# A change to a kernel

A Trainium2 kernel in raw Bass. Each change is traced through the code before it is run; then its result is given, and at the end why.

## The inputs

From the reference program:

~~~python
D_MODEL = 1024
BATCH = 1
SEQ = 256
DEPTH = 1
N_META = 16
CONV_CH = D_MODEL
CONV_WIDTH = 31
RET_HEADS = 4
RET_DK = 256
RET_DV = 512
RET_CHUNK = 128
ROPE_BASE = 10000.0
COLS_CONV = 2 * CONV_CH
COLS_Q = RET_HEADS * RET_DK
COLS_K = RET_HEADS * RET_DK
COLS_V = RET_HEADS * RET_DV
COLS_G = RET_HEADS * RET_DV
COLS_GATE = 2 * D_MODEL
PROJ_COLS = COLS_CONV + COLS_Q + COLS_K + COLS_V + COLS_G + COLS_GATE
N_EXPERTS = 32
TOP_K = 4
D_EXPERT = D_MODEL
SWIGLU_LIMIT = 7.0
SWIGLU_ALPHA = 1.702
EXPERT_BLOCK = 128
EPS = 1e-5
kernel_name = "hybrid_conv_retention_moe_block"
_drawn_inputs = setup_inputs
def setup_inputs(seed: int = 0) -> dict:
    key = jax.random.key(seed)
    ks = jax.random.split(key, 24)
    f32 = jnp.float32
    nrm = lambda k, shape, scale: jax.random.normal(k, shape, f32) * scale
    gain = lambda k, shape: 1.0 + 0.02 * jax.random.normal(k, shape, f32)
    return {
        "x": jax.random.normal(ks[0], (BATCH, SEQ, D_MODEL), f32),
        "meta_tokens": nrm(ks[1], (N_META, D_MODEL), 1.0),
        "norm_mix_w": gain(ks[2], (DEPTH, D_MODEL)),
        "w_in": nrm(ks[3], (DEPTH, D_MODEL, PROJ_COLS), D_MODEL ** -0.5),
        "conv_dw_w": nrm(ks[4], (DEPTH, CONV_WIDTH, CONV_CH), CONV_WIDTH ** -0.5),
        "conv_dw_b": nrm(ks[5], (DEPTH, CONV_CH), 0.02),
        "conv_ln_w": gain(ks[6], (DEPTH, CONV_CH)),
        "conv_ln_b": nrm(ks[7], (DEPTH, CONV_CH), 0.02),
        "w_conv_out": nrm(ks[8], (DEPTH, CONV_CH, D_MODEL), CONV_CH ** -0.5),
        "b_conv_out": nrm(ks[9], (DEPTH, D_MODEL), 0.02),
        "ret_gn_w": gain(ks[10], (DEPTH, RET_HEADS * RET_DV)),
        "w_ret_out": nrm(ks[11], (DEPTH, RET_HEADS * RET_DV, D_MODEL), (RET_HEADS * RET_DV) ** -0.5),
        "w_mix_out": nrm(ks[12], (DEPTH, D_MODEL, D_MODEL), D_MODEL ** -0.5),
        "norm_ffn_w": gain(ks[13], (DEPTH, D_MODEL)),
        "w_router": nrm(ks[14], (DEPTH, D_MODEL, N_EXPERTS), D_MODEL ** -0.5),
        "b_router": nrm(ks[15], (DEPTH, N_EXPERTS), 0.01),
        "w_gate_up": nrm(ks[16], (DEPTH, N_EXPERTS, D_MODEL, 2 * D_EXPERT), D_MODEL ** -0.5),
        "b_gate_up": nrm(ks[17], (DEPTH, N_EXPERTS, 2 * D_EXPERT), 0.02),
        "w_down": nrm(ks[18], (DEPTH, N_EXPERTS, D_EXPERT, D_MODEL), D_EXPERT ** -0.5),
        "b_down": nrm(ks[19], (DEPTH, N_EXPERTS, D_MODEL), 0.02),
        "norm_final_w": gain(ks[20], (D_MODEL,)),
    }
def setup_inputs(seed=0):
    import zlib
    import numpy as np
    out = dict(_drawn_inputs(seed))
    spreads = {}
    factors = {'b_gate_up': 5.497, 'b_down': 6.367, 'norm_final_w': 2.958}
    for name, (base, spread) in spreads.items():
        noise = np.random.default_rng([zlib.crc32(name.encode()), seed]).standard_normal(out[name].shape)
        drawn = base * np.exp(spread * noise) if base else spread * noise
        out[name] = __import__('jax').numpy.asarray(drawn.astype(out[name].dtype))
    for name, factor in factors.items():
        out[name] = (out[name] * factor).astype(out[name].dtype)
    return out
~~~

## The kernel

This version passes the check below. Parts that the changes do not touch are left out, as marked.

~~~python
from contextlib import ExitStack
import concourse.bass as bass
from concourse import mybir
F32 = mybir.dt.float32
I32 = mybir.dt.int32
U32 = mybir.dt.uint32
R32 = mybir.dt.float32r
BF16 = mybir.dt.bfloat16
ALU = mybir.AluOpType
ACT = mybir.ActivationFunctionType
AX_X = mybir.AxisListType.X
P = 128
D = 1024
KC = D // P
META = 16
REAL = 256
TT = REAL // P
# ... lines 18 to 23 left out
VC = DV // P
UNIT = 256
HID = 512
NE = 32
TOPK = 4
SLOTS = 64
MAXB = 48
LOADS = 12
AHEAD = 4
PLACES = 16
FIXED = 28
# ... lines 35 to 41 left out
TAP0, LNW, LNB, BCO, GNW, FNW = 0, 256, 264, 272, 280, 296
NPAR = 304
class Chain:
    def __init__(self, eng, sem):
        self.eng, self.sem, self.base, self.n = eng, sem, 0, 0
# ... lines 47 to 49 left out
    def wait(self, back=0):
# ... lines 51 to 57 left out
def build_block(nc, a, out):
    with ExitStack() as ctx:
        def sb(name, shape, dt=F32):
            return ctx.enter_context(nc.sbuf_tensor(name, shape, dt))
        def sem(name):
            return ctx.enter_context(nc.semaphore(name))
        pb = ctx.enter_context(nc.psum_tensor("pb", [P, 8, 512], F32))
        n_parts, n_rt, n_scratch = 2 * KC * TALL, 5 * VC * REAL, 11296
        late_w = sb("late_w", [P, n_parts + n_rt])
        parts = nc.alloc_sbuf_tensor_at("parts", [P, n_parts], R32, offset=nc.sbuf_base - 4 * (n_parts + n_rt))
        rT = late_w[:, n_parts:n_parts + n_rt].rearrange("p (a b) -> p a b", b=REAL)
        ylo = nc.alloc_sbuf_tensor_at("ylo", [P, 5 * VC, REAL], R32, offset=nc.sbuf_base - 4 * n_rt)
        hx = sb("hx", [P, TT, D])
        cv = sb("cv", [P, KC, REAL])
        cvlo = nc.alloc_sbuf_tensor_at("cvlo", [P, KC, REAL], R32, offset=nc.sbuf_base - 4 * KC * REAL)
        ubuf = sb("ubuf", [P, KC * (PADL + TALL)])
        work = sb("work", [P, n_scratch + 6 * KC * UNIT])
# ... lines 75 to 83 left out
        par = sb("par", [P, NPAR])
        ident = sb("ident", [P, P])
        ones = sb("ones", [P, P])
        before = sb("before", [P, P])
        iota_s = sb("iota_s", [P, SLOTS])
        iota_e = sb("iota_e", [P, NE])
        iota_b = sb("iota_b", [P, MAXB])
        mhalf = sb("mhalf", [P, 1])
# ... lines 92 to 98 stand in the diff
        off = sb("off", [P, MAXB])
        hw = sb("hw", [P, TT, D])
        yhi01 = nc.alloc_sbuf_tensor_at("yhi01", [P, 2 * VC, REAL], R32, offset=nc.sbuf_base - 4 * TT * D)
        hot1 = sb("hot1", [P, TT, SLOTS])
        slotc = sb("slotc", [P, TT])
# ... lines 104 to 115 left out
        xT = ubuf[:, 0:512].rearrange("p (k n) -> p k n", k=KC)
# ... lines 117 to 119 left out
        flat = work[:, 0:n_scratch]
        at = [0]
# ... lines 122 to 151 left out
        prow = dflat[:, 5 * D:5 * D + 384].rearrange("p (a b) -> p a b", a=3)
        junk1 = dflat[:, 5 * D + 384:6 * D + 384]
        sq = flat[:, 0:KC * REAL].rearrange("p (a b) -> p a b", a=KC)
        sga = flat[:, n_scratch - 2 * KC * REAL:n_scratch - KC * REAL].rearrange("p (a b) -> p a b", a=KC)
        sgb = flat[:, n_scratch - KC * REAL:n_scratch].rearrange("p (a b) -> p a b", a=KC)
# ... lines 157 to 162 stand in the diff
        sig = flat[0:SLOTS, 1280:1280 + HID]
        gates = flat[:, 1792:1792 + REAL]
        pick = flat[:, 2048:3072]
        act = pick[0:SLOTS, :].rearrange("p (s n) -> p s n", s=2)
        at[0] = 3072
        wr = tmp(KC, NE)
        brb, nblk, pend = tmp(NE), tmp(NE), tmp(NE)
# ... lines 170 to 183 stand in the diff
        cols = sem("cols")
        colse = sem("colse")
        a_full, b_full = sem("a_full"), sem("b_full")
        a_free, b_free = sem("a_free"), sem("b_free")
        sq_done, vr_done, pow_done, xn_done = (sem(n) for n in ("sq_done", "vr_done", "pow_done", "xn_done"))
# ... lines 189 to 203 left out
            sem(n) for n in ("xc_done", "lsq_done", "lnv_done", "lnp_done", "lnd_done", "lnx_done", "ln_done"))
        gb_done, merged = sem("gb_done"), sem("merged")
# ... lines 206 to 213 stand in the diff
        min_rdy, clip_rdy, sig_rdy, prod_rdy, act_rdy = (
            sem(n) for n in ("min_rdy", "clip_rdy", "sig_rdy", "prod_rdy", "act_rdy"))
        turned, at_rdy = sem("turned"), sem("at_rdy")
        down_done, y_rdy, scat_done = sem("down_done"), sem("y_rdy"), sem("scat_done")
# ... lines 218 to 224 stand in the diff
        w_ro = a["w_ret_out"][0].rearrange("(k p) n -> p k n", p=P)
        w_mo = a["w_mix_out"][0].rearrange("(k p) n -> p k n", p=P)
        w_gu, w_dn = a["w_gate_up"], a["w_down"]
        def expert_src(e, of, i):
            if isinstance(e, int):
                return of[e, i, :, :]
            return of[bass.ds(e, 1), i, :, :].rearrange("o p n -> p (o n)")
# ... lines 232 to 245 left out
        def place_at(n, count=1):
            if n < 4:
                return split_w[:, n * 2 * D:(n + count) * 2 * D]
            if n < 8:
                return late_w[:, (n - 4) * 2 * D:(n - 4 + count) * 2 * D]
            first = n_scratch - 4 * D + (n - 8) * 2 * D
            return work[:, first:first + count * 2 * D]
        block = ctx.enter_context(nc.Block())
        @block.sync
        def _(sp):
# ... lines 256 to 262 left out
            def four(i, e):
                b = (i - 1) // 3
# ... lines 265 to 270 stand in the diff
                sp.dma_start(place_at(AHEAD + n, 2), expert_src(e, of, i // 4)[:, i % 4 * 2 * D:(i % 4 + 2) * 2 * D]).then_inc(l_in[n // 2], 16)
            xr = a["x"][0].rearrange("(t p) n -> p t n", p=P)
            for t in range(TT):
                sp.dma_start(hx[:, t, :], xr[:, t, :]).then_inc(x_in[t], 16)
            sp.dma_start(hm[0:META, :], a["meta_tokens"]).then_inc(meta_in, 16)
            sp.dma_start(wmb, a["norm_mix_w"][0:1, :].to_broadcast([P, D])).then_inc(wmb_in, 16)
# ... lines 277 to 300 left out
            for q in range(3):
                sp.dma_start(brows[q * NE:(q + 1) * NE, 0:2 * D], a["b_gate_up"][0]).then_inc(bias_in, 16)
                sp.dma_start(brows[q * NE:(q + 1) * NE, 2 * D:3 * D], a["b_down"][0]).then_inc(bias_in, 16)
            for i in range(UC):
                load(LCONV + i, w_co, i)
            for n in range(UC):
                if n == 2:
                    sp.wait_ge(a_full, CONV0)
                    sp.wait_ge(b_full, CONV0)
                    four(1, 0)
                load(LMIX + n, w_mo, n)
            sp.wait_ge(a_full, 48)
            sp.wait_ge(b_full, 48)
# ... lines 314 to 335 stand in the diff
            rounds = sp.value_load(nblocks[0:1, 0:1], min_val=NE - 1 - FIXED, max_val=MAXB - 2 - FIXED)
            last = sp.value_load(nblocks[0:1, 1:2], min_val=NE - 1, max_val=MAXB - 2)
            def reload(b, n, e, of, j):
                sp.wait_ge(w_used, LOADS * b + (FIXED * LOADS - 2 * AHEAD + n + 2))
                later_pair(n, e, of, j)
            with sp.Fori(0, rounds) as b:
# ... lines 342 to 346 left out
                reload(b, 6, e1, w_gu, 2)
                reload(b, 8, e0, w_dn, 0)
                reload(b, 10, e0, w_dn, 2)
            el = sp.value_load(table[0:1, bass.ds(last + 1, 1)], min_val=0, max_val=NE - 1)
# ... lines 351 to 357 stand in the diff
                sp.dma_start(outr[:, t, :], osb[:, t, :]).then_inc(out_in, 16)
            sp.wait_ge(out_in, 16 * TT)
        @block.gpsimd
        def _(pool):
            pool.memset(ident[:, :], 0.0).then_inc(consts, 1)
            pool.memset(ones[:, :], 1.0).then_inc(consts, 1)
# ... lines 364 to 379 left out
            pool.memset(stat[:, 18:20], 0.0).then_inc(rope_done, 1)
# ... lines 381 to 405 left out
        def _(pe):
            def copyT(o, i, n):
                return pe.transpose(o, i, ident[0:n, 0:n])
            def keep_busy(n, bank):
                for _ in range(n):
                    pe.matmul(pb[:, bank, 0:P], ident[:, :], ident[:, :], start=True, stop=True, skip_group_check=True)
# ... lines 412 to 426 left out
            def split_project(n, odd, fill, bank, t0, free, full):
                pe.wait_ge(free, 2 * fill)
                for c in range(2):
                    pe.wait_ge(m_lo, n + c)
                    x = 2 * odd + c
                    for j in range(2):
                        for k in range(KC // 2):
                            wh, wl = (w[:, x, k * UNIT + j * P:k * UNIT + (j + 1) * P] for w in (whi, wlo))
                            first, last = c == 0 and k == 0, c == 1 and k == KC // 2 - 1
# ... lines 436 to 550 left out
            def turn_h2(t, half):
                pe.wait_ge(h2_done, 2 * t + half + 1)
# ... lines 553 to 555 left out
            def router(t, half):
                pe.wait_ge(x2e, 2 * t + half + 1)
# ... lines 558 to 560 left out
                if half:
                    ins.then_inc(lgt, 1)
            def gather_first(t, bank, half):
                pe.wait_ge(xf_rdy, t + 1)
# ... lines 565 to 571 stand in the diff
                if t:
                    pe.wait_ge(b_free, 50)
                for n in range(UC):
                    s, use = place(LMIX + n)
                    pe.wait_ge(landed[s], 16 * use)
                    for k in range(KC):
                        if t == 0 and n == 0 and k in (0, KC - 2):
                            pe.wait_ge(merged, KC if k else KC - 2)
                        if t and n == 3 and k == KC - 2:
                            pe.wait_ge(route, 1)
                            pe.matmul(pb[:, 0, 0:NE], before[:, :], mask[:, 0, :], start=True, stop=True,
                                      skip_group_check=True).then_inc(rank_done, 1)
                        ins = pe.matmul(pb[:, 2 * t + n // 2, n % 2 * UNIT:(n % 2 + 1) * UNIT], yret[:, k, t * P:(t + 1) * P],
                                        ring[:, s, k, :], start=(k == 0), stop=(k == KC - 1))
                    ins.then_inc(mix_done, 1)
# ... lines 587 to 589 left out
                    if t and n == 2:
                        turn_h2(1, 0)
                        pe.wait_ge(wr_rdy, 1)
                        router(0, 0)
                        router(0, 1)
            router(1, 0)
# ... lines 596 to 624 stand in the diff
                pe.wait_ge(e_in[0], 16)
                return place_at(n)
            def hidden(s, at, n0, sel, n=None, tokens=None):
                bank = 4 + s
                if n is not None:
                    pe.wait_ge(min_rdy, n)
                    pe.wait_ge(clip_rdy, n)
                if tokens is not None:
                    pe.wait_ge(xt_rdy, tokens)
                for i in range(4):
                    w = at(n0 + i).rearrange("p (k n) -> p k n", k=2)
                    for k in range(2):
                        for u in range(2):
                            ins = pe.matmul(pb[u * SLOTS:(u + 1) * SLOTS, bank, :], xT[:, 2 * i + k, :],
                                            w[:, k, u * HID:(u + 1) * HID], start=(i == 0 and k == 0),
                                            stop=False, skip_group_check=True)
                    if i < 3:
                        ins.then_inc(w_used, 1)
                pe.wait_ge(sel_rdy, sel)
                for u in range(2):
                    ins = pe.matmul(pb[u * SLOTS:(u + 1) * SLOTS, bank, :], pick_e[:, :],
                                    bias3[:, u * D + s * HID:u * D + (s + 1) * HID],
                                    start=False, stop=True, skip_group_check=True)
                ins.then_inc(w_used, 1)
# ... lines 649 to 657 left out
            def down(s, at, n0, i):
# ... lines 659 to 664 left out
                ins.then_inc(w_used, 1)
# ... lines 666 to 671 left out
            def turn_gates():
                for t in range(TT):
                    for c in range(2):
# ... lines 675 to 686 stand in the diff
            pe.matmul(pb[:, 0, NE:2 * NE], ones[:, :], mask[:, 0, :], start=True, stop=False, skip_group_check=True)
            pe.matmul(pb[:, 0, NE:2 * NE], ones[:, :], mask[:, 1, :], start=False, stop=True,
# ... lines 689 to 709 stand in the diff
                turn_gates()
                if more:
# ... lines 712 to 717 stand in the diff
                turn_act(1, 2 * b + 2)
                down(0, at, n0, 1)
# ... lines 720 to 740 stand in the diff
            sc.dma_start(prow[:, 0, :], rows[0][0:P, :]).then_inc(par_in, 16)
            sc.dma_start(prow[0:TAPS * KC - P, 1, :], rows[0][P:TAPS * KC, :]).then_inc(par_in, 16)
# ... lines 743 to 747 left out
            for t in range(3):
# ... lines 749 to 755 left out
                sc.activation(junk1[0:rows_, :], hm[0:META, :] if t == 2 else hx[:, t, :], ACT.Square,
                              accum_out=stat[0:rows_, t:t + 1]).then_inc(sq_done, 1)
            def bias_part(rows):
                sc.activation(bias3[rows, :], brows[rows, :], ACT.Copy).then_inc(b3_step, 1)
# ... lines 760 to 857 left out
            for u in range(RET0 + 2, RET0 + 2 * UC):
                if u == RET0 + 4:
                    sc.wait_ge(xc_done, 2)
                    sc.activation(sq, cv[:, :, :], ACT.Square).then_inc(lsq_done, 1)
                for c in range(2):
                    high(u, c)
            for k in range(KC):
                if k % (KC // 2) == 0:
                    sc.wait_ge(lnx_done, 1 + k // (KC // 2))
                sc.activation(cv[:, k, :], cv[:, k, :], ACT.Silu, scale=par[:, LNW + k:LNW + k + 1],
                              bias=par[:, LNB + k:LNB + k + 1]).then_inc(ln_done, 1)
            for c in range(2):
                part = slice(c * KC // 2, (c + 1) * KC // 2)
                sc.wait_ge(ln_done, (c + 1) * KC // 2)
                sc.activation(cvhi[:, part, :], cv[:, part, :], ACT.Copy).then_inc(cvhi_done, 1)
# ... lines 873 to 877 left out
            for i in (1, 2):
                sc.wait_ge(b3_step, 1 + i)
                bias_part(slice(i * NE, (i + 1) * NE))
            sc.wait_ge(b3_step, 5)
            bias_part(slice(2 * NE, 3 * NE))
            sc.wait_ge(h2_done, 2)
            sc.activation(junk2, hx[:, 0, :], ACT.Square, accum_out=stat[:, 0:1]).then_inc(sq_done, 1)
            def evacuate(t, half):
                sc.wait_ge(x2t, 2 * t + half + 1)
                sc.activation(xn2T[:, 4 * half:4 * half + 4, t * P:(t + 1) * P],
                              pb[:, 4 + 2 * t + half, :].rearrange("p (k n) -> p k n", n=P), ACT.Copy).then_inc(x2e, 1)
# ... lines 889 to 911 stand in the diff
                sc.wait_ge(min_rdy, n + 1)
                sc.activation(sig, hg, ACT.Sigmoid, scale=ALPHA).then_inc(sig_rdy, 1)
            def act_turned(s, n):
                sc.wait_ge(turned, n)
                sc.activation(actT[:, s, :, :], pb[:, 7, 0:4 * SLOTS].rearrange("p (c n) -> p c n", n=SLOTS),
                              ACT.Copy).then_inc(at_rdy, 1)
            def slot_gates(b):
                sc.wait_ge(ght_done, b + 1)
                sc.wait_ge(hotT_rdy, b + 1)
                sc.activation(gates, pb[:, 4, 0:REAL], ACT.Copy, accum_out=gslot).then_inc(gslot_rdy, 1)
            def weigh(b, used):
                sc.wait_ge(w_used, used)
                sc.wait_ge(scat_done, b + 1)
                sc.wait_ge(gslot_rdy, b + 1)
                sc.activation(ysb, pb[:, 6, :], ACT.Copy, scale=gslot).then_inc(y_rdy, 1)
            sigmoid(1)
            with sc.Fori(0, last) as b:
# ... lines 929 to 934 left out
                weigh(b, LOADS * b + 16)
            sigmoid(2 * last + 2)
            slot_gates(last)
# ... lines 938 to 945 stand in the diff
                              accum_out=stat[:, t:t + 1]).then_inc(sq_done, 1)
        @block.vector
        def _(dve):
            def variance(t, rows, n):
                dve.wait_ge(sq_done, n)
                dve.tensor_scalar(stat[0:rows, 3 + t:4 + t], stat[0:rows, t:t + 1], 1.0 / D, EPS, ALU.mult,
                                  ALU.add).then_inc(vr_done, 1)
            dve.memset(bias3[3 * NE:P, :], 0.0).then_inc(zeroed, 1)
            for c in (22, 23):
                dve.memset(stat[:, c:c + 1], 0.0).then_inc(b_free, 1)
# ... lines 956 to 958 left out
            for t in range(3):
                rows = META if t == 2 else P
                dve.wait_ge(pow_done, t + 1)
                dve.scalar_tensor_tensor(out=xn[0:rows, t, :], in0=hm[0:META, :] if t == 2 else hx[:, t, :],
                                         scalar=stat[0:rows, 6 + t:7 + t], in1=wmb[0:rows, :], op0=ALU.mult,
                                         op1=ALU.mult).then_inc(xn_done, 1)
            def low(u, c):
                dve.wait_ge(m_hi, 2 * u + c + 1)
                dve.tensor_tensor(wlo[:, 2 * (u % 2) + c, :], m_raw(u, c), whi[:, 2 * (u % 2) + c, :].bitcast(F32),
                                  ALU.subtract).then_inc(m_lo, 1)
# ... lines 969 to 1075 left out
            def y_low(h):
                dve.wait_ge(yhi_done, h + 1)
                part = slice((h + 1) * VC, (h + 2) * VC)
# ... lines 1079 to 1149 left out
            for c in range(2):
                m = pb[:, 5:6, 0:REAL].to_broadcast([P, KC // 2, REAL])
                part = cv[:, c * KC // 2:(c + 1) * KC // 2, :]
# ... lines 1153 to 1169 left out
            for c in range(2):
                part = cv[:, c * KC // 2:(c + 1) * KC // 2, :]
                dve.tensor_tensor(part, part, pb[:, 4:5, 0:REAL].to_broadcast([P, KC // 2, REAL]), ALU.mult).then_inc(lnx_done, 1)
            for c in range(2):
                part = slice(c * KC // 2, (c + 1) * KC // 2)
                dve.wait_ge(cvhi_done, c + 1)
                dve.tensor_tensor(cvlo[:, part, :], cv[:, part, :], cvhi[:, part, :].bitcast(F32), ALU.subtract).then_inc(cvlo_done, 1)
# ... lines 1177 to 1182 left out
            for i in range(UC):
# ... lines 1184 to 1188 left out
                for j in range(2):
                    c = 2 * i + j
                    dve.wait_ge(full, 2 * (f // 2) + 1 + j)
                    dve.scalar_tensor_tensor(out=sga[:, c, :], in0=pb[:, 2 * (f % 2) + j, 0:REAL], scalar=par[:, BCO + c:BCO + c + 1],
                                             in1=sga[:, c, :], op0=ALU.add, op1=ALU.mult).then_inc(free, 1)
                    dve.wait_ge(free, 2 * (f // 2 + 1) + 1 + j)
                    dve.tensor_tensor(yret[:, c, :], yret[:, c, :], sga[:, c, :], ALU.add).then_inc(merged, 1)
            dve.wait_ge(b3_step, 1)
            dve.tensor_tensor(brows, brows, bias3[0:3 * NE, :], ALU.subtract).then_inc(b3_step, 1)
            dve.wait_ge(b3_step, 4)
            dve.tensor_tensor(brows[2 * NE:3 * NE, :], brows[2 * NE:3 * NE, :], bias3[2 * NE:3 * NE, :],
                              ALU.subtract).then_inc(b3_step, 1)
            def residual(t, half):
# ... lines 1202 to 1210 stand in the diff
            rt = Chain(dve, route_step)
# ... lines 1212 to 1215 left out
            def choose(t):
                dve.wait_ge(lgt, t + 1)
                dve.wait_ge(pow_done, 4 + t)
                dve.scalar_tensor_tensor(out=lg[:, t, :], in0=pb[:, 4 + 2 * t, 0:NE], scalar=stat[:, 6 + t:7 + t],
                                         in1=brb[:, :], op0=ALU.mult, op1=ALU.add).then_inc(lgt_read, 1)
# ... lines 1221 to 1227 left out
                dve.tensor_reduce(mask[:, t, :], hot4[:, t].rearrange("p k e -> p e k"), AX_X, ALU.add).then_inc(route, 1)
                dve.wait_ge(route, t + 1)
            def settle(t):
                dve.wait_ge(rank_done, t + 1)
# ... lines 1232 to 1237 stand in the diff
            do(dve.tensor_copy(tabf[:, 0:NE], iota_b[:, 0:NE]))
            dve.wait_ge(rout_in, 32)
            weigh_router()
            residual(0, 0)
            residual(0, 1)
            variance(0, P, 4)
# ... lines 1244 to 1250 stand in the diff
            dve.wait_ge(half_done, 1)
            dve.wait_ge(sq_done, 6)
            dve.tensor_scalar(stat[:, 4:5], stat[:, 1:2], 1.0 / D, stat[:, 14:15], ALU.mult, ALU.add).then_inc(vr_done, 1)
# ... lines 1254 to 1256 left out
            def further_blocks():
                cnt = pb[:, 0, NE:2 * NE]
                n_more = MAXB - NE
                dve.wait_ge(rank_done, 3)
# ... lines 1261 to 1265 left out
                dve.tensor_scalar(nblocks[:, 1:2], pend[0:1, NE - 1:NE], float(NE - 1), None, ALU.add).then_inc(table_done, 1)
                dve.tensor_scalar(nblocks[:, 0:1], pend[0:1, NE - 1:NE], float(NE - 1 - FIXED), None, ALU.add).then_inc(table_done, 1)
# ... lines 1268 to 1277 left out
                do(dve.tensor_reduce(off[:, NE:MAXB], c3, AX_X, ALU.add))
                do(dve.tensor_tensor(off[:, NE:MAXB], iota_b[:, 0:n_more], off[:, NE:MAXB], ALU.subtract))
                do(dve.tensor_scalar(off[:, NE:MAXB], off[:, NE:MAXB], 1.0, float(SLOTS), ALU.add, ALU.mult))
                do(dve.memset(off[:, 0:NE], 0.0))
# ... lines 1282 to 1306 stand in the diff
                do(dve.tensor_scalar(gate4[:, t, :], gate4[:, t, :], stat[:, 12 + t:13 + t], None, ALU.mult))
                do(dve.tensor_tensor(hot4[:, t], hot4[:, t], gate4[:, t, :].rearrange("p (k o) -> p k o", o=1)
                                     .to_broadcast([P, TOPK, NE]), ALU.mult))
                do(dve.tensor_reduce(gdense[:, t, :], hot4[:, t].rearrange("p k e -> p e k"), AX_X, ALU.add))
            dve.wait_ge(table_done, 4)
            last = dve.value_load(nblocks[0:1, 1:2], min_val=NE - 1, max_val=MAXB - 2)
            def gate_rows(n, e):
                first = isinstance(e, int)
                for t in range(TT):
                    dve.tensor_scalar(gatehot[:, t, :], iota_s[:, :], slot[:, t, e:e + 1] if first else slotc[:, t:t + 1],
                                      gdense[:, t, e:e + 1] if first else gdense[:, t, bass.ds(e, 1)],
                                      ALU.is_equal, ALU.mult).then_inc(gh_rdy, 1)
                dve.wait_ge(gh_rdy, 2 * n + 2)
            def next_rows(n, e):
# ... lines 1321 to 1324 left out
                dve.tensor_scalar(slotc[:, :].rearrange("p (t o) -> p t o", o=1), here, ahead, None,
                                  ALU.subtract).then_inc(slot_step, 1)
# ... lines 1327 to 1330 left out
            def activate(s, n, used):
                dve.wait_ge(w_used, used)
# ... lines 1333 to 1338 left out
                dve.tensor_scalar(hu, pb[SLOTS:P, 4 + s, :], -LIMIT, LIMIT, ALU.max, ALU.min).then_inc(clip_rdy, 1)
                dve.wait_ge(sig_rdy, n)
                dve.tensor_tensor(sig, sig, hg, ALU.mult).then_inc(prod_rdy, 1)
                dve.wait_ge(clip_rdy, n + 1)
                dve.wait_ge(prod_rdy, n)
                dve.scalar_tensor_tensor(out=act[:, s, :], in0=hu, scalar=1.0, in1=sig, op0=ALU.add,
                                         op1=ALU.mult).then_inc(act_rdy, 1)
# ... lines 1346 to 1362 left out
            activate(1, 2 * last + 2, LOADS * last + 8)
            slots_hot(last)
            for t in range(TT):
                variance(t, P, 7 + t)
# ... lines 1367 to 1373 stand in the diff
         "b_gate_up", "w_down", "b_down", "norm_final_w"]
# ... lines 1375 to 1404 left out
~~~

## The check

Each version is built for the chip and then run in the instruction-level simulator with its race detector on. The run must end, and the outputs must be finite and agree with the reference within bounds. A version can fail by a data race, a semaphore race, a deadlock, NaN or inf, wrong values, a read of memory that it has not written, or a refusal by the build. The simulator fills memory that was never written with NaN and refuses most reads of bytes that still belong to an earlier tile. The race detector takes semaphore waits and drains, with what follows from them, as order. Queue order serves between TensorE's matmuls and transposes, except in the row-tile case below; on another engine it does not order a compute instruction's write after an earlier compute instruction's read, whatever the distance. It also counts as data races, when nothing orders them, two engines on one PSUM bank and 32-partition quadrant, reads included; two matmuls from different row tiles of one tiling mode into one bank and quadrant; and two Pool instructions in which different Q7 cores both read or both write the same 16 partitions, the cores being counted from each operand's start partition. A wait on an engine's compute instruction covers its earlier compute instructions. Most reads of SBUF or PSUM bytes last written under another tensor's name are refused, padding included.

## Change 1, to the kernel above

~~~diff
--- before.py
+++ after.py
@@ -92,7 +92,7 @@
         epsc = sb("epsc", [P, 1])
         stat = sb("stat", [P, 24])
         topi = sb("topi", [P, TT, 8], U32)
-        onehot = sb("onehot", [P, TT, SLOTS])
+        onehot = sb("onehot", [P, TT, SLOTS], BF16)
         table = sb("table", [1, MAXB + 1], I32)
         nblocks = sb("nblocks", [1, 2], I32)
         tabf = sb("tabf", [P, MAXB])
@@ -157,6 +157,7 @@
         rflat = late_w[:, n_parts:n_parts + n_rt]
         lnd = flat[:, KC * REAL:(KC + 1) * REAL].rearrange("p (t n) -> p t n", t=TT)
         brows = flat[0:3 * NE, 4096:4096 + 3 * D]
+        x3 = flat[:, 4096:4096 + 3 * D].bitcast(BF16).rearrange("p (q a b) -> p q a b", q=3, a=TT)
         gatehot = flat[:, 0:TT * SLOTS].rearrange("p (a b) -> p a b", a=TT)
         hg = flat[0:SLOTS, 256:256 + HID]
         hu = flat[0:SLOTS, 768:768 + HID]
@@ -170,14 +171,16 @@
         lg, mask, gdense, slot = (tmp(TT, NE) for _ in range(4))
         top, topf, gate4 = tmp(TT, 8), tmp(TT, TOPK), tmp(TT, TOPK)
         assert at[0] <= 4096
-        junk2 = rflat[:, 4096:5120]
+        junk2 = flat[:, 4096 + 2 * D:4096 + 3 * D]
+        rest = rflat[:, 4096:5120]
         xn2T = flat[:, 0:KC * REAL].rearrange("p (a b) -> p a b", a=KC)
         osb = rflat[:, KC * REAL:2 * KC * REAL].rearrange("p (a b) -> p a b", a=TT)
-        nwb = cv[:, :, :].rearrange("p a b -> p (a b)").rearrange("p (a b) -> p a b", a=2)
+        nwb = cv[:, :, :].rearrange("p a b -> p (a b)")[:, 0:D]
         x_in, meta_in, wmb_in = [sem(f"x_in{t}") for t in range(TT)], sem("meta_in"), sem("wmb_in")
         eid_in, par_in, bias_in, tab_in, rout_in, nwb_in = (sem(n) for n in ("eid_in", "par_in", "bias_in", "tab_in", "rout_in", "nwb_in"))
         landed = [sem(f"landed{s}") for s in range(6)]
         e_in = [sem(f"e_in{s}") for s in range(PLACES // 4)]
+        end_in = [sem(f"end_in{i}") for i in range(2)]
         l_in = [sem(f"l_in{s}") for s in range(LOADS // 2)]
         consts = sem("consts")
         masked = sem("masked")
@@ -206,8 +209,8 @@
         h2_done, x2t, x2e, lgt, route = sem("h2_done"), sem("x2t"), sem("x2e"), sem("lgt"), sem("route")
         shift_done, route_step = sem("shift_done"), sem("route_step")
         exp_done, rank_done, table_done = sem("exp_done"), sem("rank_done"), sem("table_done")
-        mix_done, hw_done, half_done, xf_rdy, first_done, wr_rdy = (
-            sem(n) for n in ("mix_done", "hw_done", "half_done", "xf_rdy", "first_done", "wr_rdy"))
+        mix_done, half_done, xf_rdy, first_done, wr_rdy = (
+            sem(n) for n in ("mix_done", "half_done", "xf_rdy", "first_done", "wr_rdy"))
         w_used = sem("w_used")
         lgt_read = sem("lgt_read")
         hid_done = sem("hid_done")
@@ -218,7 +221,7 @@
         ght_done, gslot_rdy, hotT_rdy = sem("ght_done"), sem("gslot_rdy"), sem("hotT_rdy")
         hot_rdy, gathered, xt_rdy = sem("hot_rdy"), sem("gathered"), sem("xt_rdy")
         gh_rdy, sel_rdy, sel_used, slot_step = sem("gh_rdy"), sem("sel_rdy"), sem("sel_used"), sem("slot_step")
-        zeroed, b3_step = sem("zeroed"), sem("b3_step")
+        zeroed, b3_step, x3_rdy, xr_rdy = sem("zeroed"), sem("b3_step"), sem("x3_rdy"), sem("xr_rdy")
         acc_done, fin, out_rdy, out_in = sem("acc_done"), sem("fin"), sem("out_rdy"), sem("out_in")
         w_in = a["w_in"][0].rearrange("(k p) n -> p k n", p=P)
         w_co = a["w_conv_out"][0].rearrange("(k p) n -> p k n", p=P)
@@ -265,6 +268,12 @@
                 of, q = ((w_dn, 0), (w_gu, 1), (w_gu, 0))[i % 3] if i else (w_gu, 0)
                 x = e + (b + 1 if i % 3 == 2 else b) if i else 0
                 sp.dma_start(place_at(4 * (i % 4), 4), expert_src(x, of, q)).then_inc(e_in[i % 4], 16)
+            def pair_of_four(i, e, half):
+                b = (i - 1) // 3
+                of, q = ((w_dn, 0), (w_gu, 1), (w_gu, 0))[i % 3]
+                x = e + (b + 1 if i % 3 == 2 else b)
+                sp.dma_start(place_at(4 * (i % 4) + 2 * half, 2),
+                             expert_src(x, of, q)[:, half * 4 * D:(half + 1) * 4 * D]).then_inc(e_in[i % 4], 16)
             def used(i):
                 return 4 * i + 4
             def later_pair(n, e, of, i):
@@ -314,22 +323,23 @@
             four(0, 0)
             sp.dma_start(wr, a["w_router"][0].rearrange("(k p) n -> p k n", p=P)).then_inc(rout_in, 16)
             sp.dma_start(brb, a["b_router"][0:1, :].to_broadcast([P, NE])).then_inc(rout_in, 16)
-            sp.dma_start(nwb[:, 0, :], a["norm_ffn_w"][0:1, :].to_broadcast([P, D])).then_inc(nwb_in, 16)
-            sp.dma_start(nwb[:, 1, :], a["norm_final_w"].rearrange("(o n) -> o n", o=1)[0:1, :]
+            sp.dma_start(nwb, a["norm_final_w"].rearrange("(o n) -> o n", o=1)[0:1, :]
                          .to_broadcast([P, D])).then_inc(nwb_in, 16)
             sp.wait_ge(merged, KC)
             four(2, 0)
             sp.wait_ge(mix_done, 8)
             four(3, 0)
             fours = 3 * FIXED + 1
-            trips = (fours - 5) // 12
-            sp.wait_ge(w_used, used(0))
-            four(4, 0)
+            trips = (fours - 8) // 12
+            for i in range(4, 8):
+                for half in range(2):
+                    sp.wait_ge(w_used, used(i - 4) - 2 + 2 * half)
+                    pair_of_four(i, 0, half)
             with sp.Fori(0, trips) as g:
-                for i in range(5, 17):
+                for i in range(8, 20):
                     sp.wait_ge(w_used, 4 * LOADS * g + used(i - 4))
                     four(i, 4 * g)
-            for i in range(5 + 12 * trips, fours):
+            for i in range(8 + 12 * trips, fours):
                 sp.wait_ge(w_used, used(i - 4))
                 four(i, 0)
             sp.wait_ge(table_done, 4)
@@ -351,7 +361,9 @@
             reload(rounds, 0, el, w_gu, 4)
             reload(rounds, 2, el, w_gu, 6)
             reload(rounds, 4, el, w_dn, 0)
-            reload(rounds, 6, el, w_dn, 2)
+            sp.wait_ge(w_used, LOADS * rounds + (FIXED * LOADS - 2 * AHEAD + 6 + 2))
+            for i in range(2):
+                sp.dma_start(place_at(AHEAD + 6 + i), expert_src(el, w_dn, 0)[:, (2 + i) * 2 * D:(3 + i) * 2 * D]).then_inc(end_in[i], 16)
             outr = out[0].rearrange("(t p) n -> p t n", p=P)
             for t in range(TT):
                 sp.wait_ge(out_rdy, t + 1)
@@ -565,7 +577,7 @@
                 pe.wait_ge(hot_rdy, t + 1)
                 for k in range(4 * half, 4 * half + 4):
                     ins = pe.matmul(pb[:, bank, k * SLOTS:(k + 1) * SLOTS], hw[:, t, k * P:(k + 1) * P], hot1[:, t, :],
-                                    start=True, stop=True)
+                                    start=(t == 0), stop=(t == 1), skip_group_check=True)
                 return ins
             pe.wait_ge(a_free, 50)
             for t in range(TT):
@@ -596,29 +608,36 @@
             turn_h2(1, 1)
             gather_first(0, 5, 0)
             router(1, 1)
-            gather_first(0, 5, 1).then_inc(first_done, 1)
+            gather_first(0, 7, 1)
             pe.matmul(pb[:, 1, 0:NE], ones[:, :], mask[:, 0, :], start=True, stop=False)
             keep_busy(3, 2)
             pe.wait_ge(route, 2)
             pe.matmul(pb[:, 1, 0:NE], before[:, :], mask[:, 1, :], start=False, stop=True).then_inc(rank_done, 1)
             keep_busy(2, 2)
-            gather_first(1, 3, 0).then_inc(first_done, 1)
+            gather_first(1, 5, 0).then_inc(first_done, 1)
             gather_first(1, 7, 1).then_inc(gathered, 1)
             def gather():
                 for k in range(KC):
-                    for t in range(TT):
-                        ins = pe.matmul(pb[:, 7, k * SLOTS:(k + 1) * SLOTS], hw[:, t, k * P:(k + 1) * P], onehot[:, t, :],
-                                        start=(t == 0), stop=(t == TT - 1))
+                    for n in range(3 * TT):
+                        ins = pe.matmul(pb[:, 7, k * SLOTS:(k + 1) * SLOTS], x3[:, n % 3, n // 3, k * P:(k + 1) * P],
+                                        onehot[:, n // 3, :], start=(n == 0), stop=(n == 3 * TT - 1))
                 ins.then_inc(gathered, 1)
             def fixed_unit(g, j):
                 def at(n):
                     i, part = 3 * j + 1 + n // 4, n % 4
-                    pe.wait_ge(e_in[i % 4], 48 * g + 16 * (i // 4 + 1))
+                    pe.wait_ge(e_in[i % 4], 48 * g + (16 * (i // 4 + 2) if i >= 4 else 16))
                     return place_at(4 * (i % 4) + part)
                 return at
             def later_unit(i):
                 def at(n):
                     pe.wait_ge(l_in[n // 2], 16 * i + 16)
+                    return place_at(AHEAD + n)
+                return at
+            def last_unit(i):
+                def at(n):
+                    if n < 6:
+                        return later_unit(i)(n)
+                    pe.wait_ge(end_in[n - 6], 16)
                     return place_at(AHEAD + n)
                 return at
             def first_unit(n):
@@ -675,12 +694,19 @@
                         ins = pe.matmul(pb[c * SLOTS:(c + 1) * SLOTS, 4, t * P:(t + 1) * P], gatehot[:, t, :], ident[:, :],
                                         start=True, stop=True, skip_group_check=True)
                 ins.then_inc(ght_done, 1)
-            def scatter(stop):
+            def add_residual():
+                for t in range(TT):
+                    for c in range(2):
+                        pe.matmul(pb[:, 2 * t + c, :], ident[:, :], hx[:, t, c * 512:(c + 1) * 512],
+                                  start=False, stop=False, skip_group_check=True)
+            def scatter(start=False, stop=False):
                 for t in range(TT):
                     for c in range(2):
                         rows = slice(c * SLOTS, (c + 1) * SLOTS)
                         ins = pe.matmul(pb[:, 2 * t + c, :], hotT[rows, t * P:(t + 1) * P], ysb[rows, :],
-                                        start=False, stop=stop, skip_group_check=True)
+                                        start=start, stop=stop, skip_group_check=True)
+                    if stop:
+                        ins.then_inc(acc_done, 1)
                 return ins
             pe.wait_ge(b3_step, 6)
             pe.wait_ge(zeroed, 1)
@@ -689,21 +715,18 @@
                       skip_group_check=True).then_inc(rank_done, 1)
             hidden(0, first_unit, 0, 1, tokens=1)
             pe.wait_ge(table_done, 4)
-            pe.wait_ge(h2_done, 4)
-            for t in range(TT):
-                for c in range(2):
-                    pe.matmul(pb[:, 2 * t + c, :], ident[:, :], hx[:, t, c * 512:(c + 1) * 512],
-                              start=True, stop=False, skip_group_check=True)
             rounds = pe.value_load(nblocks[0:1, 0:1], min_val=NE - 1 - FIXED, max_val=MAXB - 2 - FIXED)
             last = pe.value_load(nblocks[0:1, 1:2], min_val=NE - 1, max_val=MAXB - 2)
-            def first_half(b, at, more):
+            def first_half(b, at, more, first=False):
                 hidden(1, at, 0, b + 1, 2 * b + 1)
                 if more:
                     pe.wait_ge(hot_rdy, 2 * b + 4)
+                    if first:
+                        pe.wait_ge(xr_rdy, 4)
                     gather()
                 pe.wait_ge(hotT_rdy, b + 1)
                 pe.wait_ge(y_rdy, b + 1)
-                scatter(False).then_inc(scat_done, 1)
+                scatter(start=first).then_inc(scat_done, 1)
                 pe.wait_ge(min_rdy, 2 * b + 2)
                 pe.wait_ge(clip_rdy, 2 * b + 2)
                 pe.wait_ge(gh_rdy, 2 * b + 2)
@@ -712,6 +735,8 @@
                     pe.wait_ge(xt_rdy, b + 2)
                 turn_act(0, 2 * b + 1)
                 down_bias()
+                if not more:
+                    add_residual()
             def second_half(b, at, n0):
                 pe.wait_ge(at_rdy, 2 * b + 1)
                 down(0, at, n0, 0)
@@ -720,21 +745,23 @@
                 pe.wait_ge(at_rdy, 2 * b + 2)
                 down(1, at, n0 + 2, 0)
                 down(1, at, n0 + 2, 1)
-            def whole(b, at):
-                first_half(b, at, True)
+            def whole(b, at, first=False):
+                first_half(b, at, True, first)
                 pe.wait_ge(gslot_rdy, b + 1)
                 hidden(0, at, 4, b + 2, 2 * b + 2)
                 second_half(b, at, 8)
-            with pe.Fori(0, FIXED // 4) as g:
+            for j in range(4):
+                whole(j, fixed_unit(0, j), first=(j == 0))
+            with pe.Fori(0, FIXED // 4 - 1) as g:
                 for j in range(4):
-                    whole(4 * g + j, fixed_unit(g, j))
+                    whole(4 * g + (4 + j), fixed_unit(g, 4 + j))
             with pe.Fori(0, rounds) as i:
                 whole(i + FIXED, later_unit(i))
-            first_half(last, later_unit(rounds), False)
-            second_half(last, later_unit(rounds), 4)
+            first_half(last, last_unit(rounds), False)
+            second_half(last, last_unit(rounds), 4)
             pe.wait_ge(hotT_rdy, last + 2)
             pe.wait_ge(y_rdy, last + 2)
-            scatter(True).then_inc(acc_done, 1)
+            scatter(stop=True)
         @block.scalar
         def _(sc):
             rows = {0: a["conv_dw_w"][0].rearrange("w (c p) -> (w c) p", p=P)}
@@ -889,23 +916,33 @@
             def square_half(half):
                 sc.wait_ge(h2_done, 3 + half)
                 sc.wait_ge(sq_done, 4 + half)
-                sc.activation(junk2[:, 0:512], hx[:, 1, half * 512:(half + 1) * 512], ACT.Square,
+                sc.activation(junk2[:, 512:1024], hx[:, 1, half * 512:(half + 1) * 512], ACT.Square,
                               accum_out=stat[:, 2 - half:3 - half]).then_inc(sq_done, 1)
             def normalize(t):
                 sc.wait_ge(pow_done, 4 + t)
-                sc.wait_ge(hw_done, 2 * t + 2)
-                sc.activation(hw[:, t, :], hw[:, t, :], ACT.Copy, scale=stat[:, 6 + t:7 + t]).then_inc(xf_rdy, 1)
+                sc.wait_ge(h2_done, 2 * t + 2)
+                sc.activation(hw[:, t, :], hx[:, t, :], ACT.Copy, scale=stat[:, 6 + t:7 + t]).then_inc(xf_rdy, 1)
+            def first_part(t):
+                sc.wait_ge(xf_rdy, t + 1)
+                sc.activation(x3[:, 0, t, :], hw[:, t, :], ACT.Copy).then_inc(x3_rdy, 1)
+            def second_part(t, of):
+                sc.wait_ge(xr_rdy, 2 * t + 1)
+                sc.activation(x3[:, 1, t, :], of, ACT.Copy).then_inc(x3_rdy, 1)
             evacuate(0, 0)
             evacuate(0, 1)
             square_half(0)
             normalize(0)
+            first_part(0)
             evacuate(1, 0)
+            second_part(0, rest)
             square_half(1)
             evacuate(1, 1)
             normalize(1)
+            first_part(1)
             for t in range(TT):
                 sc.wait_ge(shift_done, t + 1)
                 sc.activation(gate4[:, t, :], gate4[:, t, :], ACT.Exp, accum_out=stat[:, 10 + t:11 + t]).then_inc(exp_done, 1)
+            second_part(1, hw[:, 1, :])
             sc.wait_ge(table_done, 4)
             last = sc.value_load(nblocks[0:1, 1:2], min_val=NE - 1, max_val=MAXB - 2)
             def sigmoid(n):
@@ -938,8 +975,8 @@
             act_turned(0, 2 * last + 1)
             act_turned(1, 2 * last + 2)
             weigh(last, LOADS * last + 12)
-            sc.wait_ge(acc_done, 1)
             for t in range(TT):
+                sc.wait_ge(acc_done, t + 1)
                 if t:
                     sc.wait_ge(sq_done, 6 + t)
                 sc.activation(junk2, pb[:, 2 * t:2 * t + 2, :].rearrange("p a b -> p (a b)"), ACT.Square,
@@ -1202,9 +1239,6 @@
                 part = slice(half * 512, (half + 1) * 512)
                 dve.wait_ge(mix_done, 4 * t + 2 * half + 2)
                 dve.tensor_tensor(hx[:, t, part], hx[:, t, part], pb[:, 2 * t + half, :], ALU.add).then_inc(h2_done, 1)
-                dve.wait_ge(nwb_in, 32)
-                dve.wait_ge(h2_done, 2 * t + half + 1)
-                dve.tensor_tensor(hw[:, t, part], hx[:, t, part], nwb[:, 0, part], ALU.mult).then_inc(hw_done, 1)
             def weigh_router():
                 col = par[:, FNW:FNW + KC].rearrange("p (k o) -> p k o", o=1).to_broadcast([P, KC, NE])
                 dve.tensor_tensor(wr, wr, col, ALU.mult).then_inc(wr_rdy, 1)
@@ -1232,6 +1266,13 @@
                 do(dve.scalar_tensor_tensor(out=slot[:, t, :], in0=pb[:, t, 0:NE], scalar=1.0, in1=mask[:, t, :],
                                             op0=ALU.add, op1=ALU.mult))
                 dve.tensor_scalar(hot1[:, t, :], iota_s[:, :], slot[:, t, 0:1], None, ALU.is_equal).then_inc(hot_rdy, 1)
+            def rest_of(t, to, parts):
+                dve.wait_ge(x3_rdy, parts)
+                dve.tensor_tensor(to, hw[:, t, :], x3[:, 0, t, :], ALU.subtract).then_inc(xr_rdy, 1)
+            def third_part(t, of, parts):
+                dve.wait_ge(x3_rdy, parts)
+                dve.wait_ge(xr_rdy, 2 * t + 1)
+                dve.tensor_tensor(x3[:, 2, t, :], of, x3[:, 1, t, :], ALU.subtract).then_inc(xr_rdy, 1)
             def shift(t):
                 dve.tensor_scalar(gate4[:, t, :], top[:, t, 0:TOPK], top[:, t, 0:1], None,
                                   ALU.subtract).then_inc(shift_done, 1)
@@ -1244,7 +1285,9 @@
             residual(1, 0)
             dve.wait_ge(sq_done, 5)
             dve.tensor_scalar(stat[:, 14:15], stat[:, 2:3], 1.0 / D, EPS, ALU.mult, ALU.add).then_inc(half_done, 1)
+            rest_of(0, rest, 1)
             choose(0)
+            third_part(0, rest, 2)
             settle(0)
             shift(0)
             residual(1, 1)
@@ -1282,25 +1325,22 @@
             def pick_rows(b):
                 col = tabf[:, b:b + 1] if isinstance(b, int) else tabf[:, bass.ds(b, 1)]
                 dve.tensor_scalar(pick_e[:, :], eid[:, :], col, None, ALU.is_equal).then_inc(sel_rdy, 1)
+            def fnw(k0, k1):
+                return par[:, FNW + k0:FNW + k1].rearrange("p (k o) -> p k o", o=1).to_broadcast([P, k1 - k0, SLOTS])
             def tokens(n):
                 dve.wait_ge(gathered, n)
-                dve.tensor_copy(xT, pb[:, 7, :].rearrange("p (k n) -> p k n", n=SLOTS)).then_inc(xt_rdy, 1)
+                dve.tensor_tensor(xT, pb[:, 7, :].rearrange("p (k n) -> p k n", n=SLOTS), fnw(0, KC), ALU.mult).then_inc(xt_rdy, 1)
             dve.wait_ge(eid_in, 16)
             pick_rows(0)
-            dve.wait_ge(first_done, 1)
-            dve.tensor_copy(xT, pb[:, 5, :].rearrange("p (k n) -> p k n", n=SLOTS)).then_inc(half_done, 1)
-            dve.wait_ge(half_done, 2)
             for half in range(2):
-                if half:
-                    dve.wait_ge(gathered, 1)
-                else:
-                    dve.wait_ge(first_done, 2)
-                part = xT[:, 4 * half:4 * half + 4, :]
-                ins = dve.tensor_tensor(part, part, pb[:, 3 + 4 * half, half * 4 * SLOTS:(half + 1) * 4 * SLOTS]
-                                        .rearrange("p (k n) -> p k n", n=SLOTS), ALU.add)
+                dve.wait_ge(gathered if half else first_done, 1)
+                ins = dve.tensor_tensor(xT[:, 4 * half:4 * half + 4, :], pb[:, 5 + 2 * half, half * 4 * SLOTS:(half + 1) * 4 * SLOTS]
+                                        .rearrange("p (k n) -> p k n", n=SLOTS), fnw(4 * half, 4 * half + 4), ALU.mult)
                 if half:
                     ins.then_inc(xt_rdy, 1)
+            rest_of(1, hw[:, 1, :], 3)
             further_blocks()
+            third_part(1, hw[:, 1, :], 4)
             for t in range(TT):
                 dve.wait_ge(exp_done, t + 1)
                 do(dve.reciprocal(stat[:, 12 + t:13 + t], stat[:, 10 + t:11 + t]))
@@ -1367,7 +1407,7 @@
             for t in range(TT):
                 dve.wait_ge(pow_done, 6 + t)
                 dve.scalar_tensor_tensor(out=osb[:, t, :], in0=pb[:, 2 * t:2 * t + 2, :].rearrange("p a b -> p (a b)"),
-                                         scalar=stat[:, 6 + t:7 + t], in1=nwb[:, 1, :], op0=ALU.mult,
+                                         scalar=stat[:, 6 + t:7 + t], in1=nwb, op0=ALU.mult,
                                          op1=ALU.mult).then_inc(out_rdy, 1)
 NAMES = ["x", "meta_tokens", "norm_mix_w", "w_in", "conv_dw_w", "conv_dw_b", "conv_ln_w", "conv_ln_b", "w_conv_out",
          "b_conv_out", "ret_gn_w", "w_ret_out", "w_mix_out", "norm_ffn_w", "w_router", "b_router", "w_gate_up",
~~~

### Trace

1. The hunks, in order.
- Tiles: `onehot` becomes BF16. New `x3` views `flat[:, 4096:7168]` as bf16 `[P, 3, 2, 1024]`. `junk2` moves from `rflat[:, 4096:5120]` to `flat[:, 6144:7168]`, and `rest` takes its old place. `nwb` shrinks to one row.
- Semaphores: `end_in`, `x3_rdy` and `xr_rdy` come in; `hw_done` goes.
- sync: `pair_of_four` loads fours 4 to 7 in halves, the loop bounds shift, and the last pair is split over `end_in`.
- tensor: `gather_first` accumulates t=0 and t=1 in banks 5 and 7. `gather` makes six bf16 passes. New: `last_unit`, `add_residual` at the end, `scatter(start=first)`, and an `acc_done` increment per t. Four units are peeled.
- scalar: `normalize` reads `hx`; `first_part` and `second_part` are new.
- vector: the `hw` multiply goes; `rest_of` and `third_part` are new; `fnw` scales `xT`.

2. Fours on sync. Place i%4 first gets 16, then two halves of 16 for i=4..7, so i=4 is ready at 48. `16 * (i // 4 + 2)` gives 48 for i=4 and 64 for i=8; `48 * g` adds three fours per trip. `trips` is (85-8)//12 = 6, which covers 8..79, and 80..84 follow in Python. The tensor side peels j=0..3 (i=1..12), then 6 trips start at i=13. The counts match.

3. Waits before those pairs. For i=4 they are `used(0) - 2 + 2 * half`, so 2 and 4. `hidden` increments once per part, and parts 0 and 1 are done at 2. Each half overwrites only consumed parts. Closed by `ins.then_inc(w_used, 1)`.

4. `x3` and the weight places. Place 8 begins at column 11296-4096 = 7200 of `work`, and `x3` ends at 7168, so they are disjoint. `rest` begins at `n_parts + 4096` in `late_w`, and places 4 to 7 need 8192 columns; TALL is in a left-out line, so this rests on `n_parts` being at least 4096. With 2·KC = 16 that means TALL of at least 256, which REAL alone supplies.

5. `x3` and `junk2` against `brows = flat[0:3 * NE, 4096:4096 + 3 * D]`. All of `brows` lies under `x3`, and columns 2D..3D of it lie exactly under the new `junk2`. Who last touches `brows`? The chain on `b3_step` is: first copy 1, DVE subtract 2, scalar copies 3 and 4, DVE subtract 5, then scalar `sc.wait_ge(b3_step, 5)` and `bias_part(slice(2 * NE, 3 * NE))`. That last one reads `brows[64:96, 0:3072]` and raises `b3_step` to 6.

6. The next scalar lines are `sc.wait_ge(h2_done, 2)` and `sc.activation(junk2, hx[:, 0, :], ACT.Square, ...)`. The square writes partitions 0..127 of `flat` columns 6144..7167, so it overwrites partitions 64..95 just read. Does the wait cover the read? Value 2 comes from DVE's `residual(0, 1)`. Before that DVE waits for `b3_step` 4, `rout_in` 32 and `mix_done` 4, none of which needs value 6.

7. Can `mix_done` 4 carry value 6 indirectly? Tensor's t=0 mix waits for `a_free` 50, `landed` and `merged`. `merged` is raised by DVE before its first bias subtract. The only printed `b3_step` 6 wait on tensor, `pe.wait_ge(b3_step, 6)`, comes after the routing matmuls. `rout_in` is issued by sync after `a_full` 48, `b_full` 48 and `four(0, 0)`, again without the bias. Lines 587 to 589 and 1212 to 1215 are left out; no printed line gives a path.

8. So a ScalarE read is followed by a ScalarE write of the same bytes with no wait between that covers the read. The check says queue order on an engine other than TensorE does not order a write after an earlier read, whatever the distance. Before the change `junk2` lay in `rflat`, away from `brows`; the move creates the pair. This is a data race on every schedule.

9. Does the same happen with `first_part(0)`, which writes columns 4096..4607 over `brows`? It waits for `xf_rdy` 1, raised by a scalar `normalize` queued after the bias copy. A wait on an engine's compute instruction covers its earlier compute instructions, so this write is ordered. Only the first square stands bare.

10. Other `x3` writes. `third_part(0)` writes q=2, t=0, the low 512 columns of `junk2`, which the first square wrote. DVE has passed `sq_done` 5 by then. `square_half` writes the upper 512, the t=1 half, after `sq_done` 4 or 5. `third_part(1)` waits for `x3_rdy` 4, which follows both squares on scalar. Ordered.

11. `gather_first` in bank 5. For t=0, k=0..3 each issue `start=True` on 64 columns of one bank, all quadrants. The Trainium skill's PSUM page says a first matmul clears the written bits of the whole 2 KiB bank on the quadrants it writes. After k=3 only columns 192..255 keep their bits. The t=1 calls have `start=False`: k=3 adds, but k=0, 1 and 2 find their bits clear and overwrite.

12. Bank 7 repeats this: k=4..7 occupy columns 256..511, and only k=7 keeps its t=0 part. Does a later add restore it? The old DVE addition of two banks is removed, so `xT` for block 0 loses six of eight chunks for expert 0's tokens in the first 128. `skip_group_check=True` silences the group check. This would be wrong values, found only when outputs are compared.

13. `gather` itself keeps each k group closed before the next opens (n runs 0..5 inside k), so its starts harm nothing. Both operands are bf16, and `onehot` holds exact 0 and 1. Tensor waits for `xr_rdy` 4 before the first use; that count needs both rest and both third parts, and the third parts wait for `x3_rdy` 2 and 4, so all of `x3` is written.

14. The accumulators. `scatter(start=True)` at b=0 opens banks 0..3 after `table_done` 4, when the counts have been read. `add_residual` runs once, in the last `first_half`, without start, and adds where the first scatter set the bits. `acc_done` rises once per t, and scalar waits t+1. Consistent.

15. Ranking. Two faults stand: the unordered ScalarE write of `junk2` over `brows` rows still being read, and the lost partial sums in banks 5 and 7. The race occurs at the first square, before the gathers, and holds whatever values result. The forecast is a data race, with wrong values as the fault behind it.

Verdict before the run: it fails with a data race (chance of passing: 4 in 100).

### Result

The version failed with a data race.

~~~text
RaceCondition: Single-core race (core 0)
WRITE(work) without proper synchronization with prior op READ(work) which is Activation instruction #223, but this WRITE is only synchronized with Activation instructions through #222.
Prior Instruction I-4418 : ACT Activation wait:S[b3_step]>=5 out=[dt.bfloat16@bias3_set+196608:[[3072, 32], [1, 3072]]] in=[dt.float32@work_set+1513472:[[23584, 32], [1, 3072]], 0, 1, 0] func=ActivationFunctionType.Copy  update:S[b3_step]++1
Current Instruction I-4420 : ACT Activation wait:S[h2_done]>=2 out=[dt.float32@work_set+6144:[[23584, 128], [1, 1024]], dt.float32@stat_set:[[24, 128], [1, 1]]] in=[dt.float32@hx_set:[[2048, 128], [1, 1024]], 0, 1, 0] func=ActivationFunctionType.Square  update:S[sq_done]++1
~~~

## Trying a fix

Steps 6 and 8 found this race: I-4418 (#223) is their last `bias_part` read, I-4420 their first square; the move of `junk2` set it off. Scalar needs `b3_step` 6. The patch also cures steps 11 and 12, and restores a wait for `nwb`, whose only printed wait, on `nwb_in`, was deleted.

~~~diff
--- before.py
+++ after.py
@@ -578,5 +578,5 @@
                 for k in range(4 * half, 4 * half + 4):
                     ins = pe.matmul(pb[:, bank, k * SLOTS:(k + 1) * SLOTS], hw[:, t, k * P:(k + 1) * P], hot1[:, t, :],
-                                    start=(t == 0), stop=(t == 1), skip_group_check=True)
+                                    start=(t == 0 and k % 4 == 0), stop=(t == 1), skip_group_check=True)
                 return ins
             pe.wait_ge(a_free, 50)
@@ -908,4 +908,5 @@
             sc.wait_ge(b3_step, 5)
             bias_part(slice(2 * NE, 3 * NE))
+            sc.wait_ge(b3_step, 6)
             sc.wait_ge(h2_done, 2)
             sc.activation(junk2, hx[:, 0, :], ACT.Square, accum_out=stat[:, 0:1]).then_inc(sq_done, 1)
@@ -1405,4 +1406,5 @@
             for t in range(TT):
                 variance(t, P, 7 + t)
+            dve.wait_ge(nwb_in, 16)
             for t in range(TT):
                 dve.wait_ge(pow_done, 6 + t)
~~~

The wait for `b3_step` 6 covers the bias read and cannot deadlock, since that read raises it. One start per bank clears stale bits; the other chunks then overwrite at t=0 and add at t=1. `nwb_in` reaches 16 with its single DMA, so the final read is ordered. The remaining risk is a left-out user of the `x3` columns or of `rest`; the printed counts and places agree. Chance of passing: 84 in 100.

The patched version passed the check.

The run confirms that the three edits together pass; the patched version was not run on a chip. It cures the race by ordering the first square after the last bias copy. The `start` edit and the wait on `nwb_in` were not tested alone, so neither is proven by the run. That last wait could as well stand before the final `variance` calls.

## Why change 1 failed

The deciding rule is the check's: queue order on an engine other than TensorE does not order a write after an earlier read. Before the change the first square wrote another tensor, `late_w`, so it shared no bytes with `brows`.

Harm to a chip is unsettled: the Trainium skill calls ScalarE's queue strict FIFO and says back-to-back ACTIVATEs overlap by about 93 ns, which alone does not settle whether a later write can reach bytes that an earlier one has yet to read.

The trace in hindsight. The forecast of a data race was right. Steps 5 to 8 decided it, and they hold.

Step 4 rests on TALL, in a left-out line, and step 7 could not see lines 587 to 589 or 1212 to 1215; the message settles step 7.

Steps 11 and 12 rest on the skill's rule that a first matmul clears the written bits of the whole bank. The failing run stopped at the race, and the patched version changes those gathers together with two other places, so no run shows the lost sums by themselves.

The trace passes over the removal of `dve.wait_ge(nwb_in, 32)`, the only printed wait on the load of `nwb`. The patched version restores that wait, for 16, the count that the one remaining load gives.

To carry over. When a scratch tile is moved onto a buffer that is read earlier, by the writing engine itself or by another and at whatever distance, check that a semaphore wait or a drain, directly or through other waits, orders the first write after the last of those reads, not merely after an earlier one.
